# A change to a kernel

A Trainium2 kernel in Tile for eight cores. Each change is traced through the code before it is run; then its result is given, and at the end why.

## The inputs

From the reference program:

~~~python
D_MODEL = 1024
BATCH = 1
SEQ = 1024
DEPTH = 1
GDN_HEADS = 4
GDN_HEAD_DIM = 128
GDN_WIDTH = GDN_HEADS * GDN_HEAD_DIM
CONV_WIDTH = 4
CHUNK = 64
SWA_HEADS = 8
SWA_HEAD_DIM = 64
SWA_WIDTH = SWA_HEADS * SWA_HEAD_DIM
DILATED_PATTERNS = ((128, 1), (512, 4), (2048, 16))
NUM_BUCKETS = 32
MAX_DISTANCE = 2048
MIX_WIDTH = GDN_WIDTH + SWA_WIDTH
IN_SIZES = (GDN_WIDTH, GDN_WIDTH, GDN_WIDTH, GDN_WIDTH, GDN_HEADS, GDN_HEADS,
            SWA_WIDTH, SWA_WIDTH, SWA_WIDTH)
IN_COLS = sum(IN_SIZES)
D_FF = ((-(-8 * D_MODEL // 3)) + 255) // 256 * 256
RMS_EPS = 1e-6
kernel_name = 'hybrid_gdn_dilated_swa_block'
_drawn_inputs = setup_float32
def setup_float32(seed: int = 0) -> dict:
    key = jax.random.key(0)
    ks = jax.random.split(key, 16)
    f32 = jnp.float32
    nrm = lambda k_, shape, scale: jax.random.normal(k_, shape, f32) * scale
    dt = jnp.exp(jax.random.uniform(ks[4], (DEPTH, GDN_HEADS), f32, math.log(1e-3), math.log(1e-1)))
    return {
        'x': nrm(ks[0], (BATCH, SEQ, D_MODEL), 1.0),
        'w_in': nrm(ks[1], (DEPTH, D_MODEL, IN_COLS), D_MODEL ** -0.5),
        'conv_w': nrm(ks[2], (DEPTH, CONV_WIDTH, 3 * GDN_WIDTH), CONV_WIDTH ** -0.5),
        'a_log': jnp.log(jax.random.uniform(ks[3], (DEPTH, GDN_HEADS), f32, 1.0, 16.0)),
        'dt_bias': dt + jnp.log(-jnp.expm1(-dt)),
        'onorm_g': 1.0 + nrm(ks[5], (DEPTH, GDN_HEAD_DIM), 0.1),
        'rel_bias': nrm(ks[6], (NUM_BUCKETS, SWA_HEADS), 0.2),
        'w_out': nrm(ks[7], (DEPTH, MIX_WIDTH, D_MODEL), MIX_WIDTH ** -0.5),
        'g_mix_pre': 1.0 + nrm(ks[8], (DEPTH, D_MODEL), 0.1),
        'g_mix_post': 1.0 + nrm(ks[9], (DEPTH, D_MODEL), 0.1),
        'w_gate': nrm(ks[10], (DEPTH, D_MODEL, D_FF), D_MODEL ** -0.5),
        'w_up': nrm(ks[11], (DEPTH, D_MODEL, D_FF), D_MODEL ** -0.5),
        'w_down': nrm(ks[12], (DEPTH, D_FF, D_MODEL), D_FF ** -0.5),
        'g_ffn_pre': 1.0 + nrm(ks[13], (DEPTH, D_MODEL), 0.1),
        'g_ffn_post': 1.0 + nrm(ks[14], (DEPTH, D_MODEL), 0.1),
    }
def setup_float32(seed=0):
    import zlib
    import numpy as np
    out = dict(_drawn_inputs(seed))
    spreads = {}
    factors = {}
    for name, (base, spread) in spreads.items():
        noise = np.random.default_rng([zlib.crc32(name.encode()), seed]).standard_normal(out[name].shape)
        drawn = base * np.exp(spread * noise) if base else spread * noise
        out[name] = __import__('jax').numpy.asarray(drawn.astype(out[name].dtype))
    for name, factor in factors.items():
        out[name] = (out[name] * factor).astype(out[name].dtype)
    return out
def setup_inputs():
    return {k: jnp.asarray(v).astype(jnp.bfloat16) for k, v in setup_float32(0).items()}
~~~

## The kernel

This version passes the check below.

~~~python
from contextlib import ExitStack
import math
import ml_dtypes
import numpy as np
from concourse import bass, mybir
from concourse.libnrt import get_dma_mask_from_physical, logical_to_physical_core_id, PhysicalAddress
F32 = mybir.dt.float32
BF16 = mybir.dt.bfloat16
AF = mybir.ActivationFunctionType
ALU = mybir.AluOpType
AX = mybir.AxisListType
NEG = -1.0e30
GROUPS = [list(range(8))]
def input_shard_spec():
    return {}
def _bucket(dist):
    d = np.maximum(dist, 1).astype(np.float32)
    log_b = 16 + (np.log(d / np.float32(16)) / np.float32(math.log(2048 / 16)) * np.float32(16)).astype(np.int32)
    return np.where(dist < 16, dist, np.minimum(log_b, 31))
def _bias_onehot():
    oh = np.zeros((33, 2048), np.float32)
    def put(col, x, dil, step):
        ok = x >= 0 and x % step == 0 and x // step <= 128
        if ok:
            oh[int(_bucket(np.array([x // step * dil]))[0]), col] = 1.0
        else:
            oh[32, col] = NEG
    for y in range(383):
        put(y, y - 127, 1, 1)
        put(384 + y, 255 - y, 1, 1)
        put(768 + y, y - 127, 4, 1)
        put(1152 + y, 255 - y, 4, 1)
    for y in range(255):
        put(1536 + y, y - 127, 16, 2)
        put(1792 + y, 127 - y, 16, 2)
    return oh
def _consts():
    i = np.arange(128)
    parts = {}
    parts["ident"] = np.eye(128)
    parts["flip"] = np.eye(128)[::-1]
    same = (i[:, None] // 16) == (i[None, :] // 16)
    parts["m16"] = -1.0 * (same & (i[:, None] > i[None, :]))
    parts["m16t"] = -1.0 * (same & (i[:, None] < i[None, :]))
    for b in (16, 32, 64):
        blk = (i[:, None] // (2 * b)) == (i[None, :] // (2 * b))
        parts["mb%d" % b] = -1.0 * (blk & (i[:, None] % (2 * b) < b) & (i[None, :] % (2 * b) >= b))
    for r in range(4):
        parts["p2_%d" % r] = (i[None, :] == (4 * (i[:, None] % 32) + r)) * 1.0
    for r in range(8):
        parts["p3_%d" % r] = (i[None, :] == (8 * (i[:, None] % 16) + r)) * 1.0
    parts["lb2"] = (i[:, None] // 32 == np.arange(4)[None, :]) * 1.0
    parts["lb3"] = (i[:, None] // 16 == np.arange(8)[None, :]) * 1.0
    parts["U"] = (i[:, None] <= i[None, :]) * 1.0
    parts["cm"] = np.where(i[:, None] <= i[None, :], 0.0, NEG)
    order = ["ident", "U", "cm", "flip"]
    parts = {k: parts[k] for k in order + [k for k in parts if k not in order]}
    off, cols = {}, []
    at = 0
    for k, v in parts.items():
        off[k] = (at, v.shape[1])
        cols.append(v)
        at += v.shape[1]
    return off, np.concatenate(cols, 1).astype(ml_dtypes.bfloat16)
def kernel(tc, ins, outs):
    with ExitStack() as es:
        _kernel(tc, tc.nc, ins, outs, es)
def _kernel(tc, nc, ins, outs, es):
    out = outs[0]
    x, w_in, conv_w = ins["x"], ins["w_in"], ins["conv_w"]
    c_off, c_np = _consts()
    cd = nc.inline_tensor(c_np, name="cst_bf")
    ohd = nc.inline_tensor(_bias_onehot().astype(ml_dtypes.bfloat16), name="cst_oh")
    LNEXP = "natural_log_exp_and_others"
    mm = nc.tensor.matmul
    sb = es.enter_context(tc.tile_pool(name="sb", bufs=1))
    ps = es.enter_context(tc.tile_pool(name="ps", bufs=6, space=bass.MemoryType.PSUM))
    dr = es.enter_context(tc.tile_pool(name="dr", bufs=1, space=bass.MemoryType.DRAM))
    work_es = ExitStack()
    wk = work_es.enter_context(tc.tile_pool(name="wk", bufs=1))
    def psum(dt=F32, fill=False):
        if fill:
            return ps.tile([128, 512], dt, tag="pf", name="pf", bufs=2)
        return ps.tile([128, 512], dt, tag="ps", name="ps")
    def small(nm, w=8, dt=F32):
        return sb.tile([128, w], dt, name=nm)
    def tmp(nm, shape=(128, 4, 128), dt=BF16):
        return wk.tile(list(shape), dt, name=nm, tag="k1", bufs=10)
    kept_n = [0]
    def kept(nm, shape=(128, 8, 128), dt=BF16):
        kept_n[0] += 1
        return wk.tile(list(shape), dt, name=nm, tag="kp%d" % (kept_n[0] - 1))
    pid = nc.partition_id()
    head = pid % 4
    swa = pid // 4
    xt = [kept(f"xt{n}", (128, 1024)) for n in range(8)]
    kept_n[0] = 0
    cst = sb.tile([128, c_np.shape[1]], BF16, name="cst")
    C = lambda k: cst[:, c_off[k][0]:c_off[k][0] + c_off[k][1]]
    nc.scalar.dma_start(out=cst[:, 0:384], in_=cd[:, 0:384])
    for n in range(8):
        nc.sync.dma_start(out=xt[n][:], in_=x[0, n * 128:(n + 1) * 128, :])
    gpre = sb.tile([128, 8], BF16, name="gpre")
    nc.scalar.dma_start(out=gpre[:], in_=ins["g_mix_pre"][0, :].rearrange("(k p) -> p k", p=128))
    W = wk.tile([128, 8, 514], BF16, name="W", tag="W")
    wv = w_in[0, :, :].rearrange("(k p) c -> p k c", p=128)
    def wload(at, n, src):
        nc.sync.dma_start(out=W[:, :, at:at + n], in_=wv[:, :, bass.ds(src, n)])
    wload(0, 128, head * 128 + swa * 2056 + 512)
    rb = sb.tile([33, 2], BF16, name="rb")
    nc.vector.memset(rb[:], 1.0)
    nc.sync.dma_start(out=rb[0:32, :], in_=ins["rel_bias"][:, bass.ds(head * 2, 2)])
    wload(512, 1, head + 2048)
    wload(513, 1, head + 2052)
    wload(128, 128, head * 128 + swa * 2056)
    wload(256, 128, head * 128 + swa * 2056 + 1024)
    cw = sb.tile([128, 3, 4], BF16, name="cw")
    cv = conv_w[0, :, :].rearrange("j c -> c j")
    for s, o_ in enumerate((512, 0, 1024)):
        nc.sync.dma_start(out=cw[:, s, :], in_=cv[bass.ds(head * 128 + o_, 128), :])
    alog, dtb, ong = small("alog", 1, BF16), small("dtb", 1, BF16), small("ong", 1, BF16)
    nc.sync.dma_start(out=alog[:], in_=ins["a_log"][0, bass.ds(head, 1)].partition_broadcast(128))
    nc.sync.dma_start(out=dtb[:], in_=ins["dt_bias"][0, bass.ds(head, 1)].partition_broadcast(128))
    nc.sync.dma_start(out=ong[:], in_=ins["onorm_g"][0, :].unsqueeze(1))
    wload(384, 128, head * 128 + 1536)
    nc.sync.dma_start(out=cst[:, 384:], in_=cd[:, 384:])
    NF = 22
    wo = sb.tile([128, 8, 1024], BF16, name="wo")
    for r in range(8):
        nc.sync.dma_start(out=wo[:, r, :], in_=ins["w_out"][0, r * 128:(r + 1) * 128, :])
    ex = sb.tile([128, 2, 1024], BF16, name="ex")
    gffn = small("gffn", 8, BF16)
    nc.sync.dma_start(out=gffn[:], in_=ins["g_ffn_pre"][0, :].rearrange("(k p) -> p k", p=128))
    xr = ex[:, 0, :]
    nc.sync.dma_start(out=xr, in_=x[0, bass.ds(pid * 128, 128), :])
    gmix = ex[:, 1, :]
    nc.sync.dma_start(out=gmix, in_=ins["g_mix_post"][0, :].partition_broadcast(128))
    wg = sb.tile([128, 8, 2816], BF16, name="wg", tag="wg")
    wu = sb.tile([128, 8, 2816], BF16, name="wu")
    for k in range(8):
        nc.sync.dma_start(out=wg[:, k, :], in_=ins["w_gate"][0, k * 128:(k + 1) * 128, :])
        nc.sync.dma_start(out=wu[:, k, :], in_=ins["w_up"][0, k * 128:(k + 1) * 128, :])
    ident = C("ident")
    eps6, mhalf = small("eps6", 1), small("mhalf")
    nc.vector.memset(eps6[:], 1e-6)
    nc.vector.memset(mhalf[:], -0.5)
    ones_b = sb.tile([128, 128], BF16, name="ones_b")
    nc.vector.memset(ones_b[:], 1.0)
    def rsqrt_p(o, w):
        return nc.gpsimd.tensor_tensor(o, o, mhalf[:, 0:w], op=ALU.pow)
    def warm(n, rhs, fill=False):
        pt = psum(fill=fill)
        for _ in range(n):
            mm(pt[:, 0:rhs.shape[-1]], lhsT=ident, rhs=rhs, start=True, stop=True)
    warm(56, cst[:, 0:128])
    nc.scalar.preload_act_table_set(LNEXP)
    hT = wk.tile([128, 8, 1024], BF16, name="hT", tag="hT")
    ssx, gpre32 = small("ssx"), small("gpre32")
    pin = tc.keep_in_program_order
    dgr = []
    def square(n):
        jk = sb.tile([128, 1024], BF16, name="jk", tag="jk", bufs=2)
        rs = ssx[:, n:n + 1]
        if n % 2 == 0:
            pin(nc.scalar.activation(jk[:], xt[n][:], AF.Square, accum_out=rs))
        else:
            pin(nc.vector.scalar_tensor_tensor(jk[:], xt[n][:], 1.0, xt[n][:], op0=ALU.mult, op1=ALU.mult, accum_out=rs))
        pin(nc.gpsimd.tensor_scalar(rs, rs, 1.0 / 1024, 1e-6, op0=ALU.mult, op1=ALU.add))
        pin(rsqrt_p(rs, 1))
    def diag(n):
        d_ = sb.tile([128, 128], BF16, name="dr", tag="dr", bufs=8)
        pin(nc.vector.tensor_scalar(d_[:], ident, ssx[:, n:n + 1], None, op0=ALU.mult))
        dgr.append(d_)
    def transposes(hf):
        for k in range(8):
            pt = psum(fill=(k % 4 == 3))
            for q in range(4):
                mm(pt[:, q * 128:(q + 1) * 128], lhsT=xt[4 * hf + q][:, k * 128:(k + 1) * 128], rhs=dgr[4 * hf + q][:], start=True, stop=True)
            dst = hT[:, k, hf * 512:(hf + 1) * 512]
            if k % 2 == 0 or (hf == 0 and k == 7):
                nc.scalar.activation(dst, pt[:], AF.Copy, scale=gpre32[:, k:k + 1])
            else:
                nc.vector.tensor_scalar(dst, pt[:], gpre32[:, k:k + 1], None, op0=ALU.mult)
    pin(nc.vector.tensor_copy(gpre32[:], gpre[:]))
    for n in (0, 1):
        square(n)
    diag(0)
    for n in (2, 3):
        square(n)
    for n in (1, 2, 3):
        diag(n)
    for n in (4, 5):
        square(n)
    diag(4)
    for n in (6, 7):
        square(n)
    for n in (5, 6, 7):
        diag(n)
    transposes(0)
    transposes(1)
    pT = {}
    for s, nm in enumerate("kqv"):
        pT[nm] = wk.tile([128, 1027], BF16, name="pT" + nm)
        nc.gpsimd.memset(pT[nm][:, 0:3], 0.0)
    def proj(m, hf, fill=False):
        pt = psum(fill=fill)
        for k in range(8):
            mm(pt[:], lhsT=W[:, k, m * 128:(m + 1) * 128], rhs=hT[:, k, hf * 512:(hf + 1) * 512], start=(k == 0), stop=(k == 7))
        return pt
    def evac2(dst, pt, h):
        if h == 0:
            nc.scalar.copy(dst, pt)
        else:
            nc.vector.tensor_copy(dst, pt)
    ba = sb.tile([128, 8, 2], F32, name="ba")
    def proj_to(s, nm, fill=False, halves=(0, 1)):
        for hf in halves:
            pt = proj(s, hf, fill)
            evac2(pT[nm][:, 3 + hf * 512:515 + hf * 512], pt[:], hf)
    send = sb.tile([128, 8, 128], BF16, name="send")
    recv = sb.tile([128, 8, 128], BF16, name="recv")
    with tc.collective(replica_groups=GROUPS, shared_outs=[recv[:]], sems=1) as cc:
        with tc.If(pid < 4) as arm:
            kept_n[0] = 0
            cw32 = small("cw32", 12)
            nc.gpsimd.tensor_copy(cw32[:], cw[:].rearrange("p s j -> p (s j)"))
            dg = wk.tile([128, 12, 128], BF16, name="dg", tag="oh")
            for s in range(3):
                nc.gpsimd.tensor_tensor(dg[:, 4 * s:4 * s + 4, :], ident.unsqueeze(1).to_broadcast([128, 4, 128]),
                                        cw32[:, 4 * s:4 * s + 4].unsqueeze(2).to_broadcast([128, 4, 128]), op=ALU.mult)
            bap = psum()
            for hf in range(2):
                proj_to(0, "k", halves=(hf,))
                for n in range(4 * hf, 4 * hf + 4):
                    for k in range(8):
                        mm(bap[:, n * 2:n * 2 + 2], lhsT=hT[:, k, n * 128:(n + 1) * 128], rhs=W[:, k, 512:514],
                           start=(k == 0), stop=(k == 7))
            nc.vector.tensor_copy(ba[:], bap[:, 0:16].rearrange("p (n t) -> p n t", t=2))
            b_, a_ = ba[:, :, 0], ba[:, :, 1]
            e1, g = small("e1"), small("g")
            al32, dt32, nega, ong32 = small("al32", 1), small("dt32", 1), small("nega", 1), small("ong32", 1)
            nc.vector.tensor_copy(al32[:], alog[:])
            nc.vector.tensor_copy(dt32[:], dtb[:])
            nc.vector.tensor_copy(ong32[:], ong[:])
            z, az = small("z"), small("az")
            nc.vector.tensor_scalar(e1[:], b_, -40.0, None, op0=ALU.max)
            nc.vector.tensor_scalar(z[:], a_, dt32[:, 0:1], None, op0=ALU.add)
            nc.vector.tensor_scalar(az[:], z[:], -1.0, None, op0=ALU.mult)
            nc.vector.tensor_tensor(az[:], az[:], z[:], op=ALU.max)
            nc.scalar.activation(nega[:], al32[:], AF.Exp)
            nc.scalar.activation(az[:], az[:], AF.Exp, scale=-1.0)
            nc.scalar.activation(az[:], az[:], AF.Ln, bias=1.0)
            nc.scalar.activation(e1[:], e1[:], AF.Exp, scale=-1.0)
            nc.vector.tensor_scalar(nega[:], nega[:], -1.0, None, op0=ALU.mult)
            nc.vector.tensor_scalar(e1[:], e1[:], 1.0, None, op0=ALU.add)
            nc.vector.tensor_scalar(z[:], z[:], 0.0, None, op0=ALU.max)
            nc.vector.tensor_add(z[:], z[:], az[:])
            nc.vector.tensor_scalar(g[:], z[:], nega[:, 0:1], None, op0=ALU.mult)
            gh, gl = small("gh", 8, BF16), small("gl", 8, BF16)
            nc.vector.tensor_copy(gh[:], g[:])
            nc.vector.tensor_sub(gl[:], g[:], gh[:])
            U = C("U")
            pg = psum()
            mm(pg[:, 0:8], lhsT=U, rhs=gh[:], start=True, stop=False)
            mm(pg[:, 0:8], lhsT=U, rhs=gl[:], start=False, stop=True)
            mm(pg[:, 256:264], lhsT=ones_b[:], rhs=gh[:], start=True, stop=False)
            mm(pg[:, 256:264], lhsT=ones_b[:], rhs=gl[:], start=False, stop=True)
            gc, gt, ngc = small("gc"), small("gt"), small("ngc")
            nc.vector.tensor_scalar(ngc[:], pg[:, 0:8], -1.0, None, op0=ALU.mult)
            nc.vector.tensor_copy(gc[:], pg[:, 0:8])
            nc.vector.tensor_copy(gt[:], pg[:, 256:264])
            egc, ekd, ge = small("egc"), small("ekd"), small("ge")
            nc.vector.tensor_sub(ekd[:], gt[:], gc[:])
            nc.scalar.activation(egc[:], gc[:], AF.Exp)
            nc.scalar.activation(ekd[:], ekd[:], AF.Exp)
            nc.scalar.activation(ge[:], gt[:], AF.Exp)
            vsc = small("vsc")
            nc.gpsimd.tensor_tensor(vsc[:], e1[:], mhalf[:], op=ALU.pow)
            geI = kept("geI")
            nc.gpsimd.tensor_tensor(geI[:], ge[:].unsqueeze(2).to_broadcast([128, 8, 128]),
                                    ident.unsqueeze(1).to_broadcast([128, 8, 128]), op=ALU.mult)
            DT = kept("DT")
            last_exp = None
            for h in range(2):
                pt = psum()
                for n in range(4 * h, 4 * h + 4):
                    o = pt[:, (n % 4) * 128:(n % 4 + 1) * 128]
                    mm(o, lhsT=ident, rhs=C("cm"), start=True, stop=False)
                    mm(o, lhsT=gh[:, n:n + 1].to_broadcast([128, 128]), rhs=U, start=False, stop=False)
                    mm(o, lhsT=gl[:, n:n + 1].to_broadcast([128, 128]), rhs=U, start=False, stop=True)
                for n in range(4 * h, 4 * h + 4):
                    ai = nc.scalar.activation(DT[:, n, :], pt[:, (n % 4) * 128:(n % 4 + 1) * 128], AF.Exp, bias=ngc[:, n:n + 1])
                    tc.keep_in_program_order(ai)
            tok = {}
            def conv(s, nm, fill=False):
                tok[nm] = []
                for h in range(2):
                    pt = psum(fill=fill)
                    for n in range(4 * h, 4 * h + 4):
                        for j in range(4):
                            mm(pt[:, (n % 4) * 128:(n % 4 + 1) * 128], lhsT=pT[nm][:, n * 128 + j:n * 128 + j + 128],
                               rhs=dg[:, s * 4 + j, :], start=(j == 0), stop=(j == 3))
                    t = wk.tile([128, 4, 128], BF16, name="tok" + nm, tag="tok%s%d" % (nm, h))
                    ai = nc.scalar.activation(t[:].rearrange("p n c -> p (n c)"), pt[:], AF.Silu)
                    if s == 0 and h == 0:
                        tc.keep_in_program_order(ai)
                    tok[nm].append(t)
            ssk, ssq = small("ssk"), small("ssq")
            ksc, qsc, kgs, kds, qds = (small(n) for n in ("ksc", "qsc", "kgs", "kds", "qds"))
            kg, vt, kd, qd = kept("kg"), kept("vt"), kept("kd"), kept("qd")
            def scale_to(dst, src, sc, eng):
                for h in range(2):
                    if eng is nc.vector:
                        for q in range(4):
                            n = 4 * h + q
                            eng.tensor_scalar(dst(h)[:, q, :], src[h][:, q, :], sc[:, n:n + 1], None, op0=ALU.mult)
                    else:
                        tc.keep_in_program_order(eng.tensor_tensor(
                            dst(h), src[h][:], sc[:, 4 * h:4 * h + 4].unsqueeze(2).to_broadcast([128, 4, 128]), op=ALU.mult))
            def norm_scale(nm, ss, sc, mul_e1):
                ts = []
                for h in range(2):
                    cs = slice(4 * h, 4 * h + 4)
                    for q in range(4):
                        sq = sb.tile([128, 128], BF16, name="sq", tag="jk", bufs=2)
                        src, acc = tok[nm][h][:, q, :], ss[:, 4 * h + q:4 * h + q + 1]
                        if h == 1 and mul_e1:
                            nc.scalar.activation(sq[:], src, AF.Square, accum_out=acc)
                        else:
                            nc.vector.scalar_tensor_tensor(sq[:], src, 1.0, src, op0=ALU.mult, op1=ALU.mult, accum_out=acc)
                    if mul_e1:
                        nc.vector.scalar_tensor_tensor(sc[:, cs], ss[:, cs], 1e-6, e1[:, cs], op0=ALU.add, op1=ALU.mult)
                    else:
                        nc.vector.tensor_scalar(sc[:, cs], ss[:, cs], 1e-6, 128.0, op0=ALU.add, op1=ALU.mult)
                    tc.keep_in_program_order(rsqrt_p(sc[:, cs], 4))
                    if not mul_e1:
                        continue
                    t = wk.tile([128, 4, 128], BF16, name=nm + "t", tag="kt%d" % h)
                    for q in range(4):
                        nc.vector.tensor_scalar(t[:, q, :], tok[nm][h][:, q, :], sc[:, 4 * h + q:4 * h + q + 1], None, op0=ALU.mult)
                    ts.append(t)
                return ts
            conv(0, "k")
            kt = norm_scale("k", ssk, ksc, True)
            nc.vector.tensor_mul(kds[:], ksc[:], ekd[:])
            nc.vector.tensor_mul(kgs[:], ksc[:], egc[:])
            nc.vector.tensor_scalar(kgs[:], kgs[:], -1.0, None, op0=ALU.mult)
            fl = lambda ap: ap.rearrange("p n c -> p (n c)")
            def run(fn, dt=F32, fill=False):
                pts = []
                for h in range(2):
                    pt = psum(dt, fill)
                    for n in range(4 * h, 4 * h + 4):
                        fn(n, h, n % 4, pt[:, (n % 4) * 128:(n % 4 + 1) * 128])
                    pts.append(pt)
                return pts
            def take(nm, pts, dst=None, act=1):
                ts = []
                for h in range(2):
                    o = dst[:, 4 * h:4 * h + 4, :] if dst is not None else tmp(nm)[:]
                    evac2(fl(o), pts[h][:], 0 if h < act else 1)
                    ts.append(o)
                return ts
            def add_to(nm, pts, base, act0=False):
                ts = []
                for h in range(2):
                    o = tmp(nm)[:]
                    if h == 0 and act0:
                        nc.scalar.copy(fl(o), pts[h][:])
                    else:
                        nc.vector.tensor_tensor(fl(o), pts[h][:], fl(base[h]), op=ALU.add)
                    ts.append(o)
                return ts
            with tc.high_priority():
                kT = take("kT", run(lambda n, h, q, o: nc.tensor.transpose(o, kt[h][:, q, :], ident), BF16),
                          wk.tile([128, 8, 128], BF16, name="kT"))
                pk = run(lambda n, h, q, o: mm(o, lhsT=kT[h][:, q, :], rhs=kT[h][:, q, :], start=True, stop=True))
                ATt = wk.tile([128, 8, 128], BF16, name="AT", tag="kp8")
                AT = [ATt[:, 4 * h:4 * h + 4, :] for h in range(2)]
                for h in range(2):
                    nc.vector.tensor_mul(fl(AT[h]), pk[h][:], fl(DT[:, 4 * h:4 * h + 4, :]))
                pa = run(lambda n, h, q, o: nc.tensor.transpose(o, AT[h][:, q, :], ident), BF16)
                N, NT, XT = [], [], []
                BT = wk.tile([128, 3, 8, 128], BF16, name="BT", tag="BT")
                bc4 = lambda m: m.unsqueeze(1).to_broadcast([128, 4, 128])
                for h in range(2):
                    t = tmp("NT")
                    nc.vector.tensor_tensor(t[:], AT[h], bc4(C("m16t")), op=ALU.mult)
                    NT.append(t[:])
                    t = tmp("N")
                    nc.vector.tensor_tensor(t[:], pa[h][:].rearrange("p (n c) -> p n c", n=4), bc4(C("m16")), op=ALU.mult)
                    N.append(t[:])
                for h in range(2):
                    t = tmp("XT0")
                    nc.vector.tensor_tensor(t[:], NT[h], bc4(ident), op=ALU.add)
                    XT.append(t[:])
            proj_to(1, "q", True)
            conv(1, "q", True)
            norm_scale("q", ssq, qsc, False)
            for i, b in enumerate((16, 32, 64)):
                for h in range(2):
                    tc.keep_in_program_order(nc.gpsimd.tensor_tensor(
                        BT[:, i, 4 * h:4 * h + 4, :], AT[h], bc4(C("mb%d" % b)), op=ALU.mult))
            with tc.high_priority():
                P, PT = N, NT
                for lv in range(3):
                    P2 = take("P", run(lambda n, h, q, o: mm(o, lhsT=PT[h][:, q, :], rhs=P[h][:, q, :], start=True, stop=True)), act=2)
                    if lv < 2:
                        PT2 = take("PT", run(lambda n, h, q, o: mm(o, lhsT=P[h][:, q, :], rhs=PT[h][:, q, :], start=True, stop=True)))
                    else:
                        PT2 = None
                    P, PT = P2, PT2
                    XT = add_to("XT", run(lambda n, h, q, o: mm(o, lhsT=P[h][:, q, :], rhs=XT[h][:, q, :], start=True, stop=True)), XT)
                X = take("X", run(lambda n, h, q, o: nc.tensor.transpose(o, XT[h][:, q, :], ident), BF16))
                for i in range(3):
                    Y = take("Y", run(lambda n, h, q, o: mm(o, lhsT=BT[:, i, n, :], rhs=X[h][:, q, :], start=True, stop=True)), act=2)
                    def fm(n, h, q, o):
                        mm(o, lhsT=XT[h][:, q, :], rhs=Y[h][:, q, :], start=True, stop=(h == 1))
                        if h == 0:
                            mm(o, lhsT=ident, rhs=X[h][:, q, :], start=False, stop=True)
                    X2 = add_to("XM", run(fm), X, act0=True) if i < 2 else None
                    XT = add_to("XTM", run(lambda n, h, q, o: mm(o, lhsT=Y[h][:, q, :], rhs=XT[h][:, q, :], start=True, stop=True)), XT)
                    X = X2
            proj_to(2, "v", True)
            conv(2, "v", True)
            gateT = pT["k"]
            for hf in range(2):
                pt = proj(3, hf, True)
                tc.keep_in_program_order(nc.scalar.activation(gateT[:, hf * 512:(hf + 1) * 512], pt[:], AF.Silu))
            tc.keep_in_program_order(nc.vector.tensor_mul(qds[:], qsc[:], egc[:]))
            qt = []
            for h in range(2):
                t = wk.tile([128, 4, 128], BF16, name="qt", tag="kt%d" % h)
                for q in range(4):
                    nc.vector.tensor_scalar(t[:, q, :], tok["q"][h][:, q, :], qsc[:, 4 * h + q:4 * h + q + 1], None, op0=ALU.mult)
                qt.append(t)
            hs = lambda t: (lambda h: t[:, 4 * h:4 * h + 4, :])
            scale_to(hs(kg), tok["k"], kgs, nc.gpsimd)
            scale_to(hs(kd), tok["k"], kds, nc.gpsimd)
            scale_to(hs(vt), tok["v"], vsc, nc.gpsimd)
            scale_to(hs(qd), tok["q"], qds, nc.gpsimd)
            qT = take("qT", run(lambda n, h, q, o: nc.tensor.transpose(o, qt[h][:, q, :], ident), BF16, True),
                      kept("qT"))
            pq = run(lambda n, h, q, o: mm(o, lhsT=kT[h][:, q, :], rhs=qT[h][:, q, :], start=True, stop=True), fill=True)
            aT = kept("aT")
            for h in range(2):
                nc.vector.tensor_mul(fl(aT[:, 4 * h:4 * h + 4, :]), pq[h][:], fl(DT[:, 4 * h:4 * h + 4, :]))
            Wn, Uu = kept("Wn"), kept("Uu")
            take("", run(lambda n, h, q, o: mm(o, lhsT=XT[h][:, q, :], rhs=vt[:, n, :], start=True, stop=True)), Uu)
            take("", run(lambda n, h, q, o: mm(o, lhsT=XT[h][:, q, :], rhs=kg[:, n, :], start=True, stop=True)), Wn)
            def fmt_(n, h, q, o):
                mm(o, lhsT=ident, rhs=geI[:, n, :], start=True, stop=False)
                mm(o, lhsT=Wn[:, n, :], rhs=kd[:, n, :], start=False, stop=True)
            MT = wk.tile([128, 8, 128], BF16, name="MT", tag="kp1")
            take("", run(fmt_), MT)
            def fq(n, h, q, o):
                mm(o, lhsT=qd[:, n, :], rhs=ident, start=True, stop=False)
                mm(o, lhsT=Wn[:, n, :], rhs=aT[:, n, :], start=False, stop=True)
            Q2 = wk.tile([128, 8, 128], BF16, name="Q2", tag="BT")
            pts = run(fq)
            tc.keep_in_program_order(nc.scalar.copy(fl(Q2[:, 0:4, :]), pts[0][:]))
            tc.keep_in_program_order(nc.scalar.preload_act_table_set(LNEXP))
            nc.vector.tensor_copy(fl(Q2[:, 4:8, :]), pts[1][:])
            gog = [tmp("gog") for _ in range(2)]
            for h in range(2):
                nc.vector.tensor_scalar(fl(gog[h][:]), gateT[:, h * 512:(h + 1) * 512], ong32[:, 0:1], None, op0=ALU.mult)
            pc = [psum(), psum()]
            po = [psum(), psum(), psum()]
            po_at = lambda n: (po[0], n) if n < 4 else (po[n // 2 - 1], n % 2)
            S = wk.tile([128, 8, 128], BF16, name="S", tag="kp0")
            for h in range(2):
                for q in range(4):
                    n = 4 * h + q
                    if n < 7:
                        mm(pc[h][:, q * 128:(q + 1) * 128], lhsT=kd[:, n, :], rhs=Uu[:, n, :], start=(q == 0), stop=False, skip_group_check=True)
                    pt, at = po_at(n)
                    mm(pt[:, at * 128:(at + 1) * 128], lhsT=Uu[:, n, :], rhs=aT[:, n, :], start=(at == 0), stop=False, skip_group_check=True)
            pw = psum(fill=True)
            for n in range(8):
                h, q = n // 4, n % 4
                if n < 7:
                    o = pc[h][:, q * 128:(q + 1) * 128]
                    if n > 0:
                        mm(o, lhsT=MT[:, n, :], rhs=S[:, n, :], start=False, stop=False, skip_group_check=True)
                    nc.vector.tensor_copy(S[:, n + 1, :], o)
                if n > 0:
                    pt, at = po_at(n)
                    mm(pt[:, at * 128:(at + 1) * 128], lhsT=S[:, n, :], rhs=Q2[:, n, :], start=False, stop=False, skip_group_check=True)
                    if n < 7:
                        for _ in range(4):
                            mm(pw[:, 0:128], lhsT=ident, rhs=S[:, n, :], start=True, stop=True)
                if n in (3, 5, 7):
                    p0 = 0 if n < 5 else n - 5
                    w_ = 512 if n == 3 else 256
                    cl = slice(p0 * 128, p0 * 128 + w_)
                    pt = po_at(n)[0]
                    sqo = tmp("sqo", (128, 512))
                    nc.scalar.activation(sqo[:, cl], pt[:, 0:w_], AF.Square)
                    og = sb.tile([128, 512], F32, name="og", tag="jk", bufs=2)
                    nc.vector.tensor_mul(og[:, cl], pt[:, 0:w_], fl(gog[h][:])[:, cl])
                    pss = psum()
                    mm(pss[:, 0:w_], lhsT=ones_b[:], rhs=sqo[:, cl], start=True, stop=True)
                    for _ in range({3: 0, 5: 2, 7: 20}[n]):
                        mm(pw[:, 0:w_], lhsT=ident, rhs=sqo[:, cl], start=True, stop=True)
                    rsl = tmp("rsl", (128, 256), F32) if w_ == 256 else sb.tile([128, 512], F32, name="rsl", tag="jk", bufs=2)
                    nc.scalar.activation(rsl[:, 0:w_], pss[:, 0:w_], AF.Ln, scale=1.0 / 128, bias=eps6[:, 0:1])
                    nc.scalar.activation(rsl[:, 0:w_], rsl[:, 0:w_], AF.Exp, scale=-0.5)
                    nc.vector.tensor_mul(fl(send[:, 4 * h:4 * h + 4, :])[:, cl], og[:, cl], rsl[:, 0:w_])
        with arm.Else():
            kept_n[0] = 0
            flip = C("flip")
            vec_d = dr.tile([2, 2048 + 128], BF16, name="vec_d")
            oh = []
            for c in range(4):
                oh.append(tmp("oh", (33, 512)))
                nc.gpsimd.dma_start(out=oh[c][:], in_=ohd[:, c * 512:(c + 1) * 512])
            proj_to(0, "k")
            for c in range(4):
                pt = psum()
                mm(pt[0:2, :], lhsT=rb[:, :], rhs=oh[c][:], start=True, stop=True)
                vec = tmp("vec", (2, 512))
                nc.scalar.copy(vec[:], pt[0:2, :])
                nc.gpsimd.dma_start(out=vec_d[:, c * 512:(c + 1) * 512], in_=vec[:])
            proj_to(1, "q")
            hbt = wk.tile([128, 2, 1280], BF16, name="hbt", tag="BT")
            HB = [[], []]
            for hd in range(2):
                base = vec_d[hd:hd + 1, 0:2048]
                for (o, at, n_, w_) in ((0, 0, 4, 256), (1536, 1024, 2, 128)):
                    s_ap = bass.AP(tensor=base.tensor, offset=base.offset + o, ap=[[1, 128], [w_ + 128, n_], [1, w_]])
                    nc.scalar.dma_start(out=hbt[:, hd, at:at + n_ * w_].rearrange("p (n c) -> p n c", n=n_), in_=s_ap)
                    HB[hd] += [hbt[:, hd, at + i * w_:at + (i + 1) * w_] for i in range(n_)]
            negt = sb.tile([128, 128], BF16, name="negt")
            nc.gpsimd.memset(negt[:], NEG)
            def prep(hd):
                r0, r1 = hd * 64, hd * 64 + 64
                z0 = 64 - r0
                qTa, kTa = kept("qTa%d" % hd, (128, 1024)), kept("kTa%d" % hd, (128, 1024))
                nc.gpsimd.memset(kTa[z0:z0 + 64, :], 0.0)
                nc.gpsimd.memset(kTa[z0:z0 + 1, :], 1.0)
                nc.gpsimd.memset(qTa[z0:z0 + 64, :], 0.0)
                nc.vector.tensor_scalar(qTa[r0:r1, :], pT["q"][r0:r1, 3:1027], 0.125, None, op0=ALU.mult)
                nc.vector.tensor_copy(kTa[r0:r1, :], pT["k"][r0:r1, 3:1027])
                return qTa, kTa
            def prep_v(hd):
                r0, r1 = hd * 64, hd * 64 + 64
                VA = []
                vc, oc = (0, 64) if hd == 0 else (64, 0)
                for p_, st in enumerate((1, 4, 8)):
                    va = kept("va%d%d" % (hd, p_))
                    nc.gpsimd.memset(va[:, :, oc:oc + 64], 1.0)
                    pt = ps.tile([128, 1024], BF16, tag="ps", name="ps")
                    for blk in range(8):
                        if st == 1:
                            s_ = pT["v"][r0:r1, 3 + blk * 128:3 + (blk + 1) * 128]
                        elif st == 4:
                            r, n = blk // 2, blk % 2
                            s_ = pT["v"][r0:r1, 3 + 512 * n + r:3 + 512 * n + r + 509:4]
                        else:
                            s_ = pT["v"][r0:r1, 3 + blk:3 + blk + 1017:8]
                        nc.tensor.transpose(pt[:, blk * 64:(blk + 1) * 64], s_, ident[r0:r1, r0:r1])
                    nc.vector.tensor_copy(va[:, :, vc:vc + 64], pt[:, 0:512].rearrange("p (b c) -> p b c", b=8))
                    VA.append(va)
                return VA
            def pass1(hd, qTa, kTa):
                hbs = HB[hd]
                mr = 64 if hd == 0 else 0
                m1 = sb.tile([128, 8], BF16, name="m1", tag="m1", bufs=2)
                m2 = sb.tile([128, 4, 2], BF16, name="m2", tag="m2", bufs=2)
                m3 = sb.tile([128, 8], BF16, name="m3", tag="m3", bufs=2)
                for p_, (hb, mt, st) in enumerate(((hbs[1], m1, 1), (hbs[3], m2, 4))):
                    for qf in range(4):
                        pt = psum(fill=True)
                        for q in range(2):
                            blk = qf * 2 + q
                            o = pt[:, q * 256:(q + 1) * 256]
                            if st == 1:
                                n, r = blk, 0
                                qs = qTa[:, n * 128:(n + 1) * 128]
                                ks = lambda nn: kTa[:, nn * 128:(nn + 1) * 128]
                            else:
                                n, r = blk % 2, blk // 2
                                qs = qTa[:, 512 * n + r:512 * n + r + 509:4]
                                ks = lambda nn: kTa[:, 512 * nn + r:512 * nn + r + 509:4]
                            if n == 0:
                                mm(o[:, 0:128], lhsT=ident, rhs=negt[:], start=True, stop=True)
                                mm(o[:, 128:256], lhsT=flip, rhs=hb[:, 128:256], start=True, stop=False)
                                mm(o[:, 128:256], lhsT=qs, rhs=ks(0), start=False, stop=True)
                            else:
                                mm(o, lhsT=flip, rhs=hb, start=True, stop=False)
                                kk = kTa[:, (n - 1) * 128:(n + 1) * 128] if st == 1 else kTa[:, r:r + 1021:4]
                                mm(o, lhsT=qs, rhs=kk, start=False, stop=True)
                        m_ = mt[:] if st == 1 else mt[:].rearrange("p r n -> p (r n)")
                        nc.vector.tensor_reduce(m_[:, qf * 2:qf * 2 + 2], pt[:].rearrange("p (b c) -> p b c", b=2), axis=AX.X, op=ALU.max)
                for hf in range(2):
                    pt = psum(fill=True)
                    for q in range(4):
                        r = hf * 4 + q
                        o = pt[:, q * 128:(q + 1) * 128]
                        mm(o, lhsT=flip, rhs=hbs[5], start=True, stop=False)
                        mm(o, lhsT=qTa[:, r:r + 1017:8], rhs=kTa[:, r:r + 1017:8], start=False, stop=True)
                    nc.vector.tensor_reduce(m3[:, hf * 4:hf * 4 + 4], pt[:].rearrange("p (b c) -> p b c", b=4), axis=AX.X, op=ALU.max)
                m2x = sb.tile([128, 4, 2, 4], BF16, name="m2x", tag="m2x", bufs=2)
                nc.vector.tensor_tensor(m2x[:], m2[:].unsqueeze(3).to_broadcast([128, 4, 2, 4]),
                                        C("lb2").unsqueeze(1).unsqueeze(1).to_broadcast([128, 4, 2, 4]), op=ALU.mult)
                m3x = sb.tile([128, 8, 8], BF16, name="m3x", tag="m3x", bufs=2)
                nc.vector.tensor_tensor(m3x[:], m3[:].unsqueeze(2).to_broadcast([128, 8, 8]),
                                        C("lb3").unsqueeze(1).to_broadcast([128, 8, 8]), op=ALU.mult)
                pm = psum(fill=True)
                for r in range(4):
                    mm(pm[:, 0:8], lhsT=C("p2_%d" % r), rhs=m2x[:, r, :, :].rearrange("p n l -> p (n l)"), start=(r == 0), stop=(r == 3))
                for r in range(8):
                    mm(pm[:, 256:264], lhsT=C("p3_%d" % r), rhs=m3x[:, r, :], start=(r == 0), stop=(r == 7))
                mx = sb.tile([128, 8], BF16, name="mx", tag="mx", bufs=2)
                nc.vector.tensor_tensor(mx[:], m1[:], pm[:, 0:8], op=ALU.max)
                nc.vector.tensor_tensor(mx[:], mx[:], pm[:, 256:264], op=ALU.max)
                for hf in range(2):
                    pm = psum(fill=True)
                    for q in range(4):
                        n = hf * 4 + q
                        mm(pm[mr:mr + 1, q * 128:(q + 1) * 128], lhsT=mx[:, n:n + 1], rhs=ident, start=True, stop=True)
                    nc.vector.tensor_scalar(qTa[mr:mr + 1, hf * 512:(hf + 1) * 512], pm[mr:mr + 1, :], -1.0, None, op0=ALU.mult)
            def pass2(hd, qTa, kTa, VA):
                hbs = HB[hd]
                pn = [psum(), psum()]
                started = [False, False]
                def pv(lhsT, rhs, lo, sl):
                    bk = lo // 512
                    mm(pn[bk][:, sl], lhsT=lhsT, rhs=rhs, start=not started[bk], stop=False, skip_group_check=True)
                    started[bk] = True
                nr, dn = (slice(0, 64), slice(64, 128)) if hd == 0 else (slice(64, 128), slice(0, 64))
                fl = lambda ap: ap.rearrange("p n c -> p (n c)")
                rd = [None, None]
                def finish_ln(bk):
                    rd[bk] = sb.tile([128, 512], F32, name="rden", tag="jk", bufs=2)
                    tc.keep_in_program_order(nc.scalar.activation(rd[bk][nr, :], pn[bk][dn, :], AF.Ln))
                def finish(bk):
                    tc.keep_in_program_order(nc.scalar.activation(rd[bk][nr, :], rd[bk][nr, :], AF.Exp, scale=-1.0))
                    nc.vector.tensor_tensor(fl(send[nr, 4 * bk:4 * bk + 4, :]), pn[bk][nr, :], rd[bk][nr, :], op=ALU.mult)
                for hf in range(2):
                    pt = psum()
                    for q in range(4):
                        r = hf * 4 + q
                        o = pt[:, q * 128:(q + 1) * 128]
                        mm(o, lhsT=flip, rhs=hbs[4], start=True, stop=False)
                        mm(o, lhsT=kTa[:, r:r + 1017:8], rhs=qTa[:, r:r + 1017:8], start=False, stop=True)
                    pr = tmp("pr", (128, 512))
                    nc.scalar.activation(pr[:], pt[:], AF.Exp)
                    for q in range(4):
                        r = hf * 4 + q
                        pv(VA[2][:, r, :], pr[:, q * 128:q * 128 + 64], 0, slice(r, r + 505, 8))
                        pv(VA[2][:, r, :], pr[:, q * 128 + 64:q * 128 + 128], 512, slice(r, r + 505, 8))
                for r in range(4):
                    pt = psum()
                    o = pt[:, 0:256]
                    mm(o, lhsT=flip, rhs=hbs[2], start=True, stop=False)
                    mm(o, lhsT=kTa[:, r:r + 509:4], rhs=qTa[:, r:r + 1021:4], start=False, stop=True)
                    o = pt[:, 256:384]
                    mm(o, lhsT=flip, rhs=hbs[2][:, 0:128], start=True, stop=False)
                    mm(o, lhsT=kTa[:, 512 + r:512 + r + 509:4], rhs=qTa[:, 512 + r:512 + r + 509:4], start=False, stop=True)
                    pr = tmp("pr", (128, 512))
                    nc.scalar.activation(pr[:, 0:384], pt[:, 0:384], AF.Exp)
                    pv(VA[1][:, 2 * r, :], pr[:, 0:128], 0, slice(r, r + 509, 4))
                    pv(VA[1][:, 2 * r, :], pr[:, 128:256], 512, slice(r, r + 509, 4))
                    pv(VA[1][:, 2 * r + 1, :], pr[:, 256:384], 512, slice(r, r + 509, 4))
                for qf in range(4):
                    pt = psum()
                    for q in range(2):
                        kt_ = qf * 2 + q
                        wdt = 256 if kt_ < 7 else 128
                        o = pt[:, q * 256:q * 256 + wdt]
                        mm(o, lhsT=flip, rhs=hbs[0][:, 0:wdt], start=True, stop=False)
                        mm(o, lhsT=kTa[:, kt_ * 128:(kt_ + 1) * 128], rhs=qTa[:, kt_ * 128:kt_ * 128 + wdt], start=False, stop=True)
                    tot = 512 if qf < 3 else 384
                    pr = tmp("pr", (128, 512))
                    ai = nc.scalar.activation(pr[:, 0:tot], pt[:, 0:tot], AF.Exp)
                    if qf == 3:
                        tc.keep_in_program_order(ai)
                    for q in range(2):
                        kt_ = qf * 2 + q
                        for c in range(2 if kt_ < 7 else 1):
                            t0_ = (kt_ + c) * 128
                            pv(VA[0][:, kt_, :], pr[:, q * 256 + c * 128:q * 256 + (c + 1) * 128], t0_, slice(t0_ % 512, t0_ % 512 + 128))
                    if qf == 2:
                        finish_ln(0)
                finish(0)
                finish_ln(1)
                finish(1)
                if hd == 1:
                    warm(24, pr[:, 0:384], True)
            st_ = [prep(0), prep(1)]
            pass1(0, *st_[0])
            proj_to(2, "v")
            VA_ = [prep_v(0), prep_v(1)]
            pass1(1, *st_[1])
            pass2(0, *st_[0], VA_[0])
            pass2(1, *st_[1], VA_[1])
        inc = cc.remote_dma_broadcast_einops(recv[:], send[:], remote_sem=cc.sems[0], rearrange="R p S c -> S p R c")
        cc.wait_inc(cc.sems[0], inc, acquire=[recv[:]])
    work_es.close()
    bk_ = es.enter_context(tc.tile_pool(name="bk", bufs=1))
    hv = lambda t, hf: t[:, hf * 512:(hf + 1) * 512]
    wide = lambda nm, dt=F32, tag=None: bk_.tile([128, 1024], dt, name=nm, tag=tag or nm)
    gpost = wide("gpost", BF16)
    st2 = small("st2", 24)
    c = lambda n: st2[:, n:n + 1]
    g32 = small("g32")
    nc.vector.tensor_copy(g32[:], gffn[:])
    nc.scalar.copy(c(23), send[:, 7, 127:128])
    tc.keep_in_program_order(nc.scalar.preload_act_table(AF.Silu))
    wd = bk_.tile([128, NF, 1024], BF16, name="wd")
    nc.gpsimd.tensor_copy(gpost[:, 0:1], recv[:, 0, 0:1])
    nc.gpsimd.tensor_copy(wd[:, :, 0:1], recv[:, 0, 0:NF].unsqueeze(2))
    for f in range(NF):
        nc.sync.dma_start(out=wd[:, f, :], in_=ins["w_down"][0, f * 128:(f + 1) * 128, :])
    nc.sync.dma_start(out=gpost[:], in_=ins["g_ffn_post"][0, :].partition_broadcast(128))
    gath = sb.tile([128, 8, 1024], BF16, name="gath", tag="wg")
    u, x1b = wide("u"), wide("x1b", BF16)
    h2T = bk_.tile([128, 8, 128], BF16, name="h2T")
    parts = ((0, 512), (512, 256), (768, 256))
    pm = []
    for lo, n_ in parts:
        pt = psum()
        for r in range(8):
            mm(pt[:, 0:n_], lhsT=recv[:, r, :], rhs=wo[:, r, lo:lo + n_], start=(r == 0), stop=(r == 7))
        pm.append(pt)
    pin = tc.keep_in_program_order
    for i, (lo, n_) in enumerate(parts):
        cl, p_ = slice(lo, lo + n_), pm[i][:, 0:n_]
        jk = bk_.tile([128, 512], BF16, name="jka%d" % i)
        pin(nc.scalar.activation(jk[:, 0:n_], p_, AF.Square, scale=1.0 / 32, accum_out=c(i)))
        pin(nc.vector.tensor_tensor(u[:, cl], p_, gmix[:, cl], op=ALU.mult))
        if i == 0:
            warm(8, jk[:], True)
        if i == 1:
            nc.gpsimd.tensor_scalar(c(3), c(0), c(1), 1e-6, op0=ALU.add, op1=ALU.add)
    rs1, rs2, rs3, rsq = c(4), c(5), c(6), c(7)
    nc.gpsimd.tensor_tensor(rs1, c(3), c(2), op=ALU.add)
    rsqrt_p(rs1, 1)
    for lo, n_ in parts:
        cl = slice(lo, lo + n_)
        pin(nc.vector.scalar_tensor_tensor(x1b[:, cl], u[:, cl], rs1, xr[:, cl], op0=ALU.mult, op1=ALU.add))
    pts = [psum(), psum()]
    for k in range(8):
        mm(pts[k % 2][:, k // 2 * 128:(k // 2 + 1) * 128], lhsT=x1b[:, k * 128:(k + 1) * 128], rhs=ident, start=True, stop=True)
    for hf in range(2):
        jk = bk_.tile([128, 512], BF16, name="jkb", bufs=2)
        sq = lambda: pin(nc.scalar.activation(jk[:], hv(x1b, hf), AF.Square, scale=1.0 / 32, accum_out=c(8 + hf)))
        if hf == 0:
            sq()
    for k in range(8):
        src = pts[k % 2][:, k // 2 * 128:(k // 2 + 1) * 128]
        if k % 2 == 0:
            pin(nc.scalar.activation(h2T[:, k, :], src, AF.Copy, scale=g32[:, k:k + 1]))
        else:
            pin(nc.vector.tensor_scalar(h2T[:, k, :], src, g32[:, k:k + 1], None, op0=ALU.mult))
    sq()
    for hf in range(2):
        pin(nc.vector.scalar_tensor_tensor(hv(u, hf), hv(u, hf), rs1, hv(xr, hf), op0=ALU.mult, op1=ALU.add))
    nc.gpsimd.tensor_scalar(rs2, c(8), c(9), 1e-6, op0=ALU.add, op1=ALU.add)
    rsqrt_p(rs2, 1)
    nc.gpsimd.tensor_tensor(rsq, rs2, rs2, op=ALU.mult)
    d2 = bk_.tile([128, 2, 128], BF16, name="d2")
    d2f = bk_.tile([128, 128], F32, name="d2f")
    rb2 = bk_.tile([128, 128], F32, name="rb2")
    def bcast_rs2():
        pin(nc.vector.tensor_scalar(d2f[:], ident, rs2, None, op0=ALU.mult))
        pin(nc.vector.tensor_copy(d2[:, 0, :], d2f[:]))
        pin(nc.vector.tensor_sub(d2[:, 1, :], d2f[:], d2[:, 0, :]))
        pr2 = psum(fill=True)
        for i in range(2):
            pin(mm(pr2[:, 0:128], lhsT=ones_b[:], rhs=d2[:, i, :], start=(i == 0), stop=(i == 1)))
        pin(nc.vector.tensor_copy(rb2[:], pr2[:, 0:128]))
    act = bk_.tile([128, NF, 128], BF16, name="act")
    def up_gate(f2):
        pt = psum()
        for i, w_ in enumerate((wg, wg, wu, wu)):
            f = 2 * f2 + i % 2
            for k in range(8):
                ins_ = mm(pt[:, i * 128:(i + 1) * 128], lhsT=w_[:, k, f * 128:(f + 1) * 128], rhs=h2T[:, k, :], start=(k == 0), stop=(k == 7))
        if f2 == 1:
            pin(ins_)
        return pt
    def glu(f2, pt):
        sg = bk_.tile([128, 2, 128], F32, name="sg", bufs=3)
        nc.vector.tensor_tensor(sg[:], pt[:, 0:256].rearrange("p (f c) -> p f c", f=2), rb2[:].unsqueeze(1).to_broadcast([128, 2, 128]), op=ALU.mult)
        sl = bk_.tile([128, 256], BF16, name="sl", bufs=3)
        nc.scalar.activation(sl[:], sg[:].rearrange("p f c -> p (f c)"), AF.Silu)
        nc.vector.tensor_tensor(act[:, 2 * f2:2 * f2 + 2, :].rearrange("p f c -> p (f c)"), pt[:, 256:512], sl[:], op=ALU.mult)
    first = [up_gate(f2) for f2 in range(2)]
    bcast_rs2()
    for f2 in range(NF // 2):
        glu(f2, first[f2] if f2 < 2 else up_gate(f2))
    def phys(arm, rank):
        base = arm.logical - arm.logical % 8
        p = logical_to_physical_core_id(base + rank, arm.node_id_4)
        return p, PhysicalAddress.from_phys(p, node_id=arm.node_id_4), get_dma_mask_from_physical(arm.pa.phys, p)
    pd = []
    for lo, n_ in parts:
        pt = psum()
        for f in range(NF):
            mm(pt[:, 0:n_], lhsT=act[:, f, :], rhs=wd[:, f, lo:lo + n_], start=(f == 0), stop=(f == NF - 1))
        pd.append(pt)
    y = wide("y")
    fin = wide("fin", BF16)
    for i, (lo, n_) in enumerate(parts):
        cl, p_ = slice(lo, lo + n_), pd[i][:, 0:n_]
        jk = bk_.tile([128, 512], BF16, name="jkb", bufs=2)
        nc.scalar.activation(jk[:, 0:n_], p_, AF.Square, scale=1.0 / 32, accum_out=c(18 + i))
        nc.vector.scalar_tensor_tensor(y[:, cl], p_, rs2, gpost[:, cl], op0=ALU.mult, op1=ALU.mult)
        if i == 1:
            nc.gpsimd.tensor_tensor(c(18), c(18), c(19), op=ALU.add)
            nc.gpsimd.tensor_scalar(c(18), c(18), rsq, 1e-6, op0=ALU.mult, op1=ALU.add)
    nc.gpsimd.tensor_scalar(rs3, c(20), rsq, c(18), op0=ALU.mult, op1=ALU.add)
    rsqrt_p(rs3, 1)
    for lo, n_ in parts:
        cl = slice(lo, lo + n_)
        nc.vector.scalar_tensor_tensor(fin[:, cl], y[:, cl], rs3, u[:, cl], op0=ALU.mult, op1=ALU.add)
    halves = (slice(0, 512), slice(512, 1024))
    ranks = ((4, 8), (1, 4))
    with tc.collective(replica_groups=GROUPS, shared_outs=[gath[:]], sems=4) as cc:
        for arm in tc.SwitchCoreId([mybir.EngineType.Pool], n=128):
            me = arm.logical % 8
            if me:
                _, pa, mask = phys(arm, 0)
                for i, cl in enumerate(halves):
                    cc.remote_dma(gath[:, me, cl], fin[:, cl], remote_sem=cc.sems[(0 if me >= 4 else 2) + i],
                                  pid=pa.pnc, routing_id=pa.rid, dma_engine_mask=mask)
            else:
                cc.wait_entry_barrier(synchronizes=[])
                for g, (r0, r1) in enumerate(ranks):
                    tot = 0
                    for r in range(r0, r1):
                        p, _, _ = phys(arm, r)
                        tot += bin(get_dma_mask_from_physical(p, arm.pa.phys)).count("1")
                    for i, cl in enumerate(halves):
                        cc.wait_inc(cc.sems[2 * g + i], tot, acquire=[gath[:, r0:r1, cl]])
    nc.sync.dma_start(out=out[0, 0:128, :], in_=fin[:], cond=pid < 1)
    for g, (r0, r1) in enumerate(ranks):
        for cl in halves:
            q = nc.sync if g == 0 else nc.scalar
            q.dma_start(out=out[0, r0 * 128:r1 * 128, cl].rearrange("(r p) c -> p r c", p=128),
                        in_=gath[:, r0:r1, cl], cond=pid < 1)
~~~

## The check

Each version is built for the chip and then run in the instruction-level simulator with its race detector on. The run must end, and the outputs must be finite and agree with the reference within bounds. A version can fail by a data race, a semaphore race, a deadlock, NaN or inf, wrong values, a read of memory that it has not written, or a refusal by the build. The simulator fills memory that was never written with NaN and refuses most reads of bytes that still belong to an earlier tile. Tile gives a tile its slot at its first write; tiles of one tag take their slots in the order in which the code first writes them, while other ready work may be reordered; a deadlock over slots is found when the kernel is built.

## Change 1, to the kernel above

~~~diff
--- before.py
+++ after.py
@@ -487,8 +487,7 @@
                     pt, at = po_at(n)
                     mm(pt[:, at * 128:(at + 1) * 128], lhsT=S[:, n, :], rhs=Q2[:, n, :], start=False, stop=False, skip_group_check=True)
                     if n < 7:
-                        for _ in range(4):
-                            mm(pw[:, 0:128], lhsT=ident, rhs=S[:, n, :], start=True, stop=True)
+                        mm(pw[:], lhsT=S[:, n, :], rhs=fl(aT[:, 0:4, :]), start=True, stop=True)
                 if n in (3, 5, 7):
                     p0 = 0 if n < 5 else n - 5
                     w_ = 512 if n == 3 else 256
@@ -500,8 +499,8 @@
                     nc.vector.tensor_mul(og[:, cl], pt[:, 0:w_], fl(gog[h][:])[:, cl])
                     pss = psum()
                     mm(pss[:, 0:w_], lhsT=ones_b[:], rhs=sqo[:, cl], start=True, stop=True)
-                    for _ in range({3: 0, 5: 2, 7: 20}[n]):
-                        mm(pw[:, 0:w_], lhsT=ident, rhs=sqo[:, cl], start=True, stop=True)
+                    for _ in range({3: 0, 5: 1, 7: 11}[n]):
+                        mm(pw[:], lhsT=sqo[:, p0 * 128:p0 * 128 + 128], rhs=fl(aT[:, 0:4, :]), start=True, stop=True)
                     rsl = tmp("rsl", (128, 256), F32) if w_ == 256 else sb.tile([128, 512], F32, name="rsl", tag="jk", bufs=2)
                     nc.scalar.activation(rsl[:, 0:w_], pss[:, 0:w_], AF.Ln, scale=1.0 / 128, bias=eps6[:, 0:1])
                     nc.scalar.activation(rsl[:, 0:w_], rsl[:, 0:w_], AF.Exp, scale=-0.5)
~~~

### Trace

1. Hunk 1 (scan loop, `if n < 7`, n = 1..6): four matmuls `mm(pw[:, 0:128], lhsT=ident, rhs=S[:, n, :])` become one, `mm(pw[:], lhsT=S[:, n, :], rhs=fl(aT[:, 0:4, :]))`. It touches the bank of `pw` (tag `pf`), S (tag `kp0`) and aT. Hunk 2 (n in 3, 5, 7): trip counts 0/2/20 become 0/1/11, and the body becomes `mm(pw[:], lhsT=sqo[:, p0*128:p0*128+128], rhs=fl(aT[:, 0:4, :]))`. It touches `pw`, sqo (tag `k1`) and aT. No semaphore, wait or allocation line changes.

2. Shapes, hunk 1. S is [128, 8, 128] BF16, so `S[:, n, :]` is [128, 128]: K = 128, M = 128. `fl` in this arm is `ap.rearrange("p n c -> p (n c)")`; the `fl` inside `pass2` is local to that function. `fl(aT[:, 0:4, :])` is [128, 512] BF16 and contiguous. The output is 128 partitions by 512 fp32, or 2048 bytes. The Trainium skill's PSUM page sets one matmul output at no more than one 2 KiB bank, 512 fp32 columns; `pw = psum(fill=True)` is [128, 512] F32, exactly one bank. The moving operand is 512 wide, which is the maximum. Legal.

3. Shapes, hunk 2. For n = 3, `range(0)` issues nothing. For n = 5, p0 = 0 and w_ = 256, so cl = 0:256; lhsT is sqo[:, 0:128], inside what `nc.scalar.activation(sqo[:, cl], ...)` wrote. For n = 7, p0 = 2 and cl = 256:512; lhsT is sqo[:, 256:384], again inside the written half. Does any trip read the unwritten half of the new sqo? Columns 256:512 at n = 5 and 0:256 at n = 7 stay unread. It closes.

4. Who writes the new operand aT? `aT = kept("aT")`, then `nc.vector.tensor_mul(fl(aT[:, 4*h:4*h+4, :]), pq[h][:], ...)`; h = 0 fills columns 0..3 in full. It comes before `fq` and the scan. S: trip 0 writes S[:, 1, :], trip 1 reads it; trip 3 writes S[:, 4, :], trip 4 reads it; trip 5 writes S[:, 6, :], trip 6 reads it. The matmul into `po` just above already reads the same S slice as stationary.

5. Does aT's longer life meet a reuse of its slot? After `kept_n[0] = 0`, the names run geI kp0, DT kp1, kg kp2, vt kp3, kd kp4, qd kp5, qT kp6, aT kp7, Wn kp8, Uu kp9. Explicit tags are ATt kp8, MT kp1 and S kp0. Nothing in this arm takes kp7 after aT. In the other arm the eighth kept tile, va10, takes kp7, but that arm is a separate block after this one. The later `bk` pool may cover these bytes; its tiles wait for the accessors of the closed pool's tiles, and the n = 7 fillers, which already read sqo from that pool late, are such accessors. No slot cycle: S is likewise live through the last trip.

6. PSUM slots. Tag `ps` has 6: pc 2, po 3, and one for pss in turn, the same as before. `pw` holds one of two `pf` slots. The first write of `pw` is still at n = 1. Later `warm(8, jk[:], True)` takes another fill tile or waits for a release by TensorE work that depends on nothing later. No cycle.

7. Does the wider write disturb a live accumulation? pc and po accumulate with `start=False` in their own banks. The skill says a starting matmul clears bits only over its own bank, so clearing the whole bank of `pw` leaves them. `pw` itself is never read, and only TensorE writes it, in issue order, from full row tiles. No collision partner exists.

8. Could the discarded values be non-finite? aT is a product of normalised q·k with DT; DT's masked entries are exp of about -1e30, hence 0. S is the state, sqo squares of finite outputs. Sums over 128 fp32 terms stay finite.

9. Neighbours and removed work. Fewer trips remove only TensorE work on `pw`; no consumer waits on it. rsl still takes `k1` and `jk` slots in the same order: og, rsl, og, og for `jk`; sqo and rsl for `k1`.

10. Weighing: no fault was found. The riskiest new access is the late read of aT[:, 0:4, :], closed by `aT = kept("aT")` on kp7 with no later claimant in the arm, and by the tensor_mul that fills it. The forecast is that the version passes with unchanged outputs.

Verdict before the run: it passes the check (chance of passing: 96 in 100).

### Result

The version passed the check.

## Why change 1 passed

A near version read memory that it had not written, or went out of bounds:

~~~text
concourse.bass_interp.WorkerFailure: Worker process crashed during simulation: 1 (exit code 1), 2 (exit code 1), 3 (exit code 1), 4 (exit code 1)
Worker 1 raised RuntimeError: Attempt to read data for sbuf tensor sqo_1297 (id: 168) accessed memory that's potentially conflicting with
- XTM_972 (line 88, id: 141)
(The other workers' errors are in this exception's `raised`, and on stderr.)
~~~

From that version to this one:

~~~diff
--- before.py
+++ after.py
@@ -501,5 +501,5 @@
                     mm(pss[:, 0:w_], lhsT=ones_b[:], rhs=sqo[:, cl], start=True, stop=True)
                     for _ in range({3: 0, 5: 1, 7: 11}[n]):
-                        mm(pw[:], lhsT=sqo[:, 256:384], rhs=fl(aT[:, 0:4, :]), start=True, stop=True)
+                        mm(pw[:], lhsT=sqo[:, p0 * 128:p0 * 128 + 128], rhs=fl(aT[:, 0:4, :]), start=True, stop=True)
                     rsl = tmp("rsl", (128, 256), F32) if w_ == 256 else sb.tile([128, 512], F32, name="rsl", tag="jk", bufs=2)
                     nc.scalar.activation(rsl[:, 0:w_], pss[:, 0:w_], AF.Ln, scale=1.0 / 128, bias=eps6[:, 0:1])
~~~

The place most easily broken is the stationary operand of the second hunk. `sqo = tmp("sqo", (128, 512))` takes a fresh `k1` tile on each of the trips n = 3, 5, 7, and `nc.scalar.activation(sqo[:, cl], pt[:, 0:w_], AF.Square)` fills only `cl`: columns 0:256 at n = 5 and 256:512 at n = 7. The line `lhsT=sqo[:, p0 * 128:p0 * 128 + 128]` follows `p0`, so it reads 0:128 at n = 5 and 256:384 at n = 7, both just written.

The near version differs in that operand alone: `sqo[:, 256:384]`. At n = 5 nothing has written those columns under the new tile. The message says the read of `sqo_1297` conflicts with `XTM_972`; `add_to("XTM", ...)` also draws from `tmp`, tag `k1`, so the bytes still counted as that earlier tile's. The trip is not named, but n = 5 is the only one that fits, since n = 3 issues no filler and n = 7 writes those columns. The deciding rule is the checker's, stated with the check: most reads of bytes that still belong to an earlier tile are refused, and this matmul's read of its stationary operand is one of them.

The other new operand, `fl(aT[:, 0:4, :])`, is filled in full by `nc.vector.tensor_mul(...)` at h = 0, and `pw[:]` is one full bank that no line reads.

On a chip. No chip run of this version is shown, and a pass in the simulator leaves that open.

The trace in hindsight. The forecast was right. Step 3 decided it, by setting each trip's slice against `cl`; the near run shows exactly the fault it tested for.

Step 5's tags stand on a recount. In the `Else` arm `prep(0)` and `prep(1)` take kp0 to kp3, `prep_v(0)` takes kp4 to kp6, and `prep_v(1)` begins at kp7 with `va10`, the eighth kept tile. In the first arm the count runs from geI at kp0 to Uu at kp9, so nothing there takes kp7 after aT.

The pass settles the doubt about slots; no line reads `pw`, so the checked outputs do not show whether the fillers' values were finite.

To carry over. When a filler or warm-up matmul takes a new slice of a partly written tile, compare that slice, trip by trip, with the columns that this trip's tile has had written.
